# A change to a kernel

A Trainium2 kernel in Tile. Each change is traced through the code before it is run; then its result is given, and at the end why.

## The inputs

From the reference program:

~~~python
D_MODEL = 1024
BATCH = 1
SEQ = 256
DEPTH = 2
MLA_HEADS = 6
MLA_Q_RANK = 384
MLA_KV_RANK = 256
MLA_NOPE = 64
MLA_ROPE = 32
MLA_QK = MLA_NOPE + MLA_ROPE
MLA_V = 64
DIFF_HEADS = 4
DIFF_QK = 64
DIFF_V = 2 * DIFF_QK
GQA_HEADS = 6
GQA_KV_HEADS = 2
GQA_GROUP = GQA_HEADS // GQA_KV_HEADS
GQA_DIM = 64
GRID_W = 64
Q_BLOCK = 128
ROPE_THETA = 10000.0
EPS = 1e-6
FFN_HIDDEN = -(-(8 * D_MODEL) // (3 * 256)) * 256
IN_SIZES = [
    MLA_Q_RANK, MLA_KV_RANK, MLA_ROPE,
    DIFF_HEADS * 2 * DIFF_QK, DIFF_HEADS * 2 * DIFF_QK, DIFF_HEADS * DIFF_V,
    GQA_HEADS * GQA_DIM, GQA_KV_HEADS * GQA_DIM, GQA_KV_HEADS * GQA_DIM,
]
IN_WIDTH = sum(IN_SIZES)
IN_OFFSETS = [int(v) for v in np.cumsum(IN_SIZES)[:-1]]
MIX_WIDTH = MLA_HEADS * MLA_V + DIFF_HEADS * DIFF_V + GQA_HEADS * GQA_DIM
HEAD_DIM = 64
NA_HEADS = 8
NA_WIDTH = NA_HEADS * HEAD_DIM
NA_KH_MAX = 8
NA_KW = 16
NA_QCOLS = 16
NA_KCOLS = NA_QCOLS + NA_KW
SW_HEADS = 8
SW_KV_HEADS = 2
SW_WINDOW = 128
def setup_inputs(seed=0):
    out = dict(first_inputs(seed))
    for name, value in second_inputs(seed + 1).items():
        if name != "x":
            out[name + "_2"] = value
    return out
def setup_inputs(seed=0):
    import zlib
    import numpy as np
    out = dict(_drawn_inputs(seed))
    spreads = {}
    factors = {'mla_q_norm': 8.0,
     'mla_kv_norm': 8.0,
     'mla_q_gain': 8.0,
     'mla_k_gain': 8.0,
     'diff_q_gain': 4.109,
     'diff_k_gain': 3.832,
     'diff_out_gain': 4.325,
     'gqa_q_gain': 8.0,
     'gqa_k_gain': 8.0,
     'ffn_norm': 3.022,
     'emb_ln_g_2': 7.748,
     'emb_ln_b_2': 7.743,
     'b_gate_2': 34.288,
     'na_rpb_2': 8.0,
     'sw_sink_2': 64.0}
    for name, (base, spread) in spreads.items():
        noise = np.random.default_rng([zlib.crc32(name.encode()), seed]).standard_normal(out[name].shape)
        drawn = base * np.exp(spread * noise) if base else spread * noise
        out[name] = __import__('jax').numpy.asarray(drawn.astype(out[name].dtype))
    for name, factor in factors.items():
        out[name] = (out[name] * factor).astype(out[name].dtype)
    return out
~~~

## The kernel

This version passes the check below. Parts that the changes do not touch are left out, as marked.

~~~python
import math
from contextlib import ExitStack
import numpy as np
import concourse.bacc as bacc
import concourse.bass as bass
import concourse.tile as tile
from concourse import mybir
from concourse.bass_utils import run_bass_kernel_spmd
F32 = mybir.dt.float32
F32R = mybir.dt.float32r
I32 = mybir.dt.int32
AF = mybir.ActivationFunctionType
OP = mybir.AluOpType
AX = mybir.AxisListType.X
PSUM = bass.MemoryType.PSUM
D = 1024
L = 2
FF = 2816
FFE = 3584
NE = 8
EPS = 1e-6
LN_EPS = 1e-5
ALPHA = (2 * L) ** 0.25
NEG = -1e30
SLOTS = 128
# ... lines 26 to 47 left out
TABS = _o
CST_W = dict(ident=128, ltri=128, ones=128, iota=128, tie=64)
CST_O = {}
# ... lines 51 to 56 left out
UAHEAD = 9
W1 = (1.0, 0.75, 0.8, 1.0)
W2 = (1.12, 1.12)
class Feed:
    def __init__(self, nc, wsp, rings):
        self.nc, self.wsp, self.rings = nc, wsp, rings
        self.units, self.pieces = [], []
        self.raws, self.tiles = {}, {}
        self.nu = self.np = 0
    def plan(self, W, nk, c0, n, cap=1024, ring="r1", off=0):
# ... lines 67 to 70 left out
        for u in range(0, nk, kk):
            kn = min(kk, nk - u)
            self.units.append((W[u * 128:(u + kn) * 128, c0:c0 + n], kn, n, ring))
            for s in range(0, kn, sk):
                m = min(sk, kn - s)
                self.pieces.append((len(self.units) - 1, s, m, n))
                out.append((len(self.pieces) - 1, off + u + s, m))
        return out
    def load(self, upto):
        while self.nu < min(upto, len(self.units)):
            ap, kn, n, ring = self.units[self.nu]
            if ring not in self.rings:
                return
            raw = self.rings[ring].tile([128, kn, n], F32, name="raw", tag="raw")
            self.nc.sync.dma_start(raw, ap.rearrange("(k p) n -> p k n", p=128))
            self.raws[self.nu] = raw
            self.nu += 1
    def split(self, upto):
        while self.np < min(upto, len(self.pieces)):
            u, s, m, n = self.pieces[self.np]
            self.load(u + UAHEAD)
            if u not in self.raws:
                return
            raw = self.raws[u]
            hi = self.wsp.tile([128, m, n], F32R, name="whi", tag="whi")
            lo = self.wsp.tile([128, m, n], F32R, name="wlo", tag="wlo")
            self.nc.scalar.activation(hi, raw[:, s:s + m], AF.Copy)
            self.nc.vector.tensor_sub(lo, raw[:, s:s + m], hi.bitcast(F32))
# ... lines 99 to 103 left out
def drain(g):
    for _ in g:
        pass
class Fill:
    def __init__(self, gen):
        self.gen, self.spent, self.due, self.done, self.held = gen, 0.0, 0.0, set(), False
    def step(self):
# ... lines 111 to 115 left out
        if isinstance(c, str):
            self.done.add(c)
# ... lines 118 to 124 left out
        self.held = False
        self.due = max(self.due, self.spent)
    def drive(self, main, each):
        for _ in main:
# ... lines 129 to 131 left out
def build(tc, T, out, stop=None):
    with ExitStack() as ctx:
        _build(ctx, tc, T, out, stop)
def _build(ctx, tc, T, out, stop):
    nc = tc.nc
    V, S, P, G = nc.vector, nc.scalar, nc.tensor, nc.gpsimd
    cst = ctx.enter_context(tc.tile_pool(name="cst", bufs=1))
    ring = ctx.enter_context(tc.tile_pool(name="ring", bufs=5))
    wsp = ctx.enter_context(tc.tile_pool(name="wsp", bufs=5))
    sm = ctx.enter_context(tc.tile_pool(name="sm", bufs=4))
    rings = {"r1": ring}
    feed = Feed(nc, wsp, rings)
    X = cst.tile([128, 2, D], F32, name="X")
    xs = T["x"].rearrange("(t p) d -> p t d", p=128)
    nc.sync.dma_start(X[:, 0], xs[:, 0])
    cc = cst.tile([128, CSTS], F32, name="cc")
    S.dma_start(cc, T["cst"])
    nc.sync.dma_start(X[:, 1], xs[:, 1])
    C = {k: cc[:, CST_O[k]:CST_O[k] + w] for k, w in CST_W.items()}
    ident = C["ident"]
    cols = cst.tile([128, L, COLS], F32, name="cols")
    G.dma_start(cols, T["cols"])
    def col(l, k, i=0):
        o = COL_O[k] + i
        return cols[:, l, o:o + 1]
    def brow(dst, name, off, n):
        src = T[name]
        G.dma_start(dst, bass.AP(tensor=src.tensor, offset=src.offset + off, ap=[[0, 128], [1, n]]))
    rows = {}
    def row(l, k):
        return rows[l][:, ROW_O[k]:ROW_O[k] + ROW_W[k]]
    mhalf = cst.tile([128, 32], F32, name="mhalf")
    V.memset(mhalf, -0.5)
    def rsq(src, mul, add, name):
        shp = list(src.shape)
        n = int(np.prod(shp[1:]))
        t = sm.tile(shp, F32, name=name + "v", tag="rsqv")
        V.tensor_scalar(t, src, mul, add, op0=OP.mult, op1=OP.add)
        r = sm.tile(shp, F32, name=name, tag="rsqr")
        mh = mhalf[:, :n]
        if len(shp) == 3:
            mh = mh.rearrange("p (a b) -> p a b", a=shp[1])
        G.tensor_tensor(r, t, mh, op=OP.pow)
        return r
    def bc(ap, n):
        return ap[:, :, None].to_broadcast(list(ap.shape) + [n])
    def bc4(r, n):
        return r[:, :, :, None].to_broadcast(list(r.shape) + [n])
    def split_t(ps, hi, lo, g=None):
        if g is not None:
            S.activation(hi, ps, AF.Copy, scale=g)
            V.scalar_tensor_tensor(lo, ps, g, hi.bitcast(F32), op0=OP.mult, op1=OP.subtract)
        else:
# ... lines 185 to 196 stand in the diff
            return (act.tile([128, m, 256], F32R, name="th", tag="th", bufs=3),
                    act.tile([128, m, 256], F32R, name="tl", tag="tl", bufs=3))
        def xb_t(src, m, th, tl, t, g=None):
            ps = pp.tile([128, m, 128], F32, name="tps", tag="pp")
            for k in range(m):
                P.transpose(ps[:, k], src[:, k * 128:k * 128 + 128], ident)
            ts = slice(t * 128, t * 128 + 128)
            split_t(ps, th[:, :, ts], tl[:, :, ts], g)
        def xb(src, m, g=None):
            th, tl = tpair(m)
            for t in range(2):
                xb_t(src[:, t], m, th, tl, t, g)
            return th, tl
        def xgain(src, m, gain):
            th, tl = tpair(m)
            for k in range(m):
                ps = pp.tile([128, 256], F32, name="tps", tag="pp")
                for t in range(2):
                    P.transpose(ps[:, t * 128:t * 128 + 128], src[:, t, k * 128:k * 128 + 128], ident)
                split_t(ps, th[:, k], tl[:, k], gain(k))
            return th, tl
        def mm3(ps, xt, k, t, hi, lo, first, last):
            xh, xl = xt
            ts = slice(t * 128, t * 128 + 128)
            P.matmul(ps, xh[:, k, ts], hi, start=first, stop=False)
            P.matmul(ps, xh[:, k, ts], lo, start=False, stop=False)
            P.matmul(ps, xl[:, k, ts], hi, start=False, stop=last)
        def lin(xt, plan, n, evac, mid=None, at=8):
            nk = plan[-1][1] + plan[-1][2]
            cost = 6 * n / 2400
            ps = [pp.tile([128, n], F32, name="mmp", tag="pp") for _ in range(2)]
            if mid is None:
                for i, k0, m in plan:
                    hi, lo = feed.get(i)
                    for j in range(m):
                        k = k0 + j
                        for t in range(2):
                            mm3(ps[t], xt[k // 4], k % 4, t, hi[:, j], lo[:, j], k == 0, k == nk - 1)
# ... lines 235 to 238 left out
            for t in range(2):
                for i, k0, m in plan:
                    hi, lo = feed.get(i, plan[0][0] + 5)
                    for j in range(m):
# ... lines 243 to 245 left out
                        mm3(ps[t], xt()[k // 4], k % 4, t, hi[:, j], lo[:, j], k == 0, k == nk - 1)
# ... lines 247 to 250 left out
        def lin_t(xbs, plans, evac, mid=None, at=4, after=None, before=None):
            ps = [[pp.tile([128, 512], F32, name="mmp", tag="pp") for _ in range(2)] for _ in range(2)]
            nb = len(plans)
            def mm(i, xt, t, k, hi, lo, m):
                for j in range(2):
                    js = slice(j * 512, j * 512 + 512)
                    mm3(ps[j][t], xt, k, t, hi[:, 0, js], lo[:, 0, js], i == 0 and k == 0, i == nb - 1 and k == m - 1)
            nxt = xbs[0]()
            for i, plan in enumerate(plans):
                cur = nxt
                m = len(plan)
                if i < nb - 1 and not (i == 0 and mid):
                    for q, (p, k, _) in enumerate(plan):
                        hi, lo = feed.get(p)
# ... lines 265 to 270 left out
                for t in range(2):
                    for q, (p, k, _) in enumerate(plan):
                        hi, lo = feed.get(p, plan[0][0] + 5)
# ... lines 274 to 289 left out
        def headsq(src, nh, d, name):
            o = sm.tile([128, 2, nh], F32, name=name, tag="hssq")
            m = nh if nh * d <= 512 else nh // 2
            for h in range(0, nh, m):
                j = hd.tile([128, 2, m, d], F32, name="hsq", tag="big")
                S.activation(j, src[:, :, h:h + m], AF.Square)
                V.tensor_reduce(o[:, :, h:h + m], j, axis=AX, op=OP.add)
            return o
        class Norm:
            def __init__(self, i, gname=None, goff=0):
                self.i = i
                self.g = tok([128, D], "ng")
                self.r, self.xg, self.st = [None, None], [None, None], [None, None]
                if i is None:
                    brow(self.g, gname, goff, D)
                else:
                    self.b = tok([128, D], "nb_")
                    brow(self.g, "lnrows", i * 2 * D, D)
                    brow(self.b, "lnrows", (i * 2 + 1) * D, D)
            def part(self, t, j):
                js = slice(j * 512, j * 512 + 512)
                if self.i is None:
                    if j == 0:
                        self.xg[t] = tok([128, D], "xg")
                        self.st[t] = sm.tile([128, 2], F32, name="xss", tag="xss")
                    V.tensor_mul(self.xg[t][:, js], X[:, t, js], self.g[:, js])
                    junk = hd.tile([128, 512], F32, name="junk", tag="big")
                    S.activation(junk, X[:, t, js], AF.Square, accum_out=self.st[t][:, j:j + 1])
                else:
                    if j == 0:
                        self.st[t] = sm.tile([128, 2, 6], F32, name="st", bufs=2)
                    V.bn_stats(self.st[t][:, j], X[:, t, js])
            def norm(self, t):
                if self.i is None:
                    o = sm.tile([128, 1], F32, name="xs1", tag="xs1")
                    V.tensor_add(o, self.st[t][:, 0:1], self.st[t][:, 1:2])
                    self.r[t] = rsq(o, 1.0 / D, EPS, "rx")
                    return
                mv = sm.tile([128, 2], F32, name="mv", bufs=2)
                V.bn_aggr(mv, self.st[t])
                r = rsq(mv[:, 1:2], 1.0, LN_EPS, "lnr")
                for j in range(2):
                    js = slice(j * 512, j * 512 + 512)
                    V.scalar_tensor_tensor(X[:, t, js], X[:, t, js], mv[:, 0:1], self.g[:, js],
                                           op0=OP.subtract, op1=OP.mult)
                for j in range(2):
                    js = slice(j * 512, j * 512 + 512)
                    V.scalar_tensor_tensor(X[:, t, js], X[:, t, js], r, self.b[:, js], op0=OP.mult, op1=OP.add)
            def xpose(self, t):
                if t == 0:
                    self.xt = [tpair(4), tpair(4)]
                src = X[:, t] if self.i is not None else self.xg[t]
                for b in range(2):
                    xb_t(src[:, b * 512:b * 512 + 512], 4, *self.xt[b], t)
            def resid(self, j, t, ps):
                js = slice(j * 512, j * 512 + 512)
                V.tensor_add(X[:, t, js], ps, X[:, t, js])
                self.part(t, j)
            def resid2(self, j, t, ps):
                js = slice(j * 512, j * 512 + 512)
                V.scalar_tensor_tensor(X[:, t, js], X[:, t, js], ALPHA, ps, op0=OP.mult, op1=OP.add)
                self.part(t, j)
        def qkT(q, k=None, kcol=None):
            ps = pp.tile([128, 2, 256], F32, name="qtp", tag="pp")
            srcs = [q] if k is None else [q, k]
            n, w = len(srcs), q(0).shape[-1]
# ... lines 356 to 366 left out
        def scores(q, qi, k, ki, rows_):
            sp = pp.tile([128, 2, 256], F32, name="sps", tag="pp")
            for t in range(2):
                ts = slice(t * 128, t * 128 + 128)
# ... lines 371 to 374 left out
        def softmax_e(sp, sc):
            mx = sm.tile([128, 2], F32, name="mx")
# ... lines 377 to 380 left out
            den = sm.tile([128, 2], F32, name="den")
# ... lines 382 to 387 left out
        def softmax_b(sp, bias, sink=None):
            e = hd.tile([128, 2, 258], F32, name="E2", tag="E", bufs=4)
            mx = sm.tile([128, 2], F32, name="mx")
# ... lines 391 to 398 left out
            den = sm.tile([128, 2], F32, name="den")
# ... lines 400 to 456 left out
        def rope(dst, src, tbl, nh, ng, f, pair=False):
# ... lines 458 to 515 left out
        PM = plan_moe(feed, T)
        def ffn(N, plan, M, evac, rstd):
            h = [tok([128, 2, n], "h") for _, n in FC]
            up, down = plan
            def hb(k0, m):
                th, tl = tpair(m)
                for t in range(2):
# ... lines 523 to 526 left out
                    ts = slice(t * 128, t * 128 + 128)
# ... lines 528 to 530 left out
            for ci, (c0, n) in enumerate(FC):
# ... lines 532 to 539 left out
                if ci == 0:
                    drain(lin(lambda: N.xt, up[ci][0], n, evg, lambda: N.xpose(1), 4 if rstd else 8))
                else:
                    drain(lin(N.xt, up[ci][0], n, evg))
                if ci == len(FC) - 1:
                    x0 = xbs[0]()
                drain(lin(N.xt, up[ci][1], n, evu))
            drain(lin_t([lambda: x0] + xbs[1:], down, evac, after=M.norm, before=lambda: M.xpose(0)))
# ... lines 548 to 550 left out
        def layer1(l, N):
# ... lines 552 to 562 left out
            def small():
                lv = row(l, "lam").rearrange("p (a b d) -> p a b d", a=2, b=2)
                lp = sm.tile([128, 2, 64], F32, name="lp", bufs=1)
                V.tensor_mul(lp, lv[:, :, 0], lv[:, :, 1])
                ls = sm.tile([128, 2], F32, name="ls", bufs=1)
                V.tensor_reduce(ls, lp, axis=AX, op=OP.add)
                le = sm.tile([128, 2], F32, name="le", bufs=1)
                S.activation(le, ls, AF.Exp)
                V.tensor_sub(nlam, le[:, 1:2], le[:, 0:1])
                V.tensor_scalar(nlam, nlam, 1.0, -linit, op0=OP.mult, op1=OP.add)
                V.tensor_mul(mcol, col(l, "gq"), col(l, "gk"))
                V.tensor_scalar(dcol, col(l, "dout"), 1.0 - linit, None, op0=OP.mult)
# ... lines 575 to 581 left out
            drain(lin(lambda: N.xt, p["gq"], 384, ev(gq), lambda: N.xpose(1), 4 if l else 8))
            drain(lin(N.xt, p["gkv"], 256, ev(gkv)))
# ... lines 584 to 594 left out
            drain(lin(N.xt, p["cq"], 384, ev(cq)))
# ... lines 596 to 620 left out
            st = {}
# ... lines 622 to 691 left out
            def msm(h):
                return lambda o: softmax_e(scores(o, 0, o, 1, slice(0, 96)), st["sq"][h // 3][:, :, h % 3])
# ... lines 694 to 697 left out
            oss = sm.tile([128, 2, 4], F32, name="oss", bufs=1)
            def dqk(h):
                hs = slice(h * 128, h * 128 + 128)
                return lambda: qkT(lambda t: st["dq"][:, t, hs], lambda t: st["dk"][:, t, hs])
            def dsm(h):
                def f(o):
                    es = [softmax_e(scores(o, 0, o, 1, slice(m * 64, m * 64 + 64)),
                                    st["sdq"][:, :, h * 2 + m]) for m in range(2)]
                    (e0, r0), (e1, r1) = es
                    c1_ = sm.tile([128, 2], F32, name="c1_")
                    V.tensor_scalar(c1_, r1, nlam, None, op0=OP.mult)
                    for t in range(2):
                        V.tensor_scalar(e0[:, t], e0[:, t], r0[:, t:t + 1], None, op0=OP.mult)
                        V.scalar_tensor_tensor(e0[:, t], e1[:, t], c1_[:, t:t + 1], e0[:, t], op0=OP.mult, op1=OP.add)
                    return e0, None
                return f
            def dfin(h):
                mh = mixb[:, :, h * 128:h * 128 + 128]
                def f(o, _):
                    j = hd.tile([128, 2, 128], F32, name="oj", tag="PT")
                    for t in range(2):
                        S.activation(j[:, t], o[:, t], AF.Square, accum_out=oss[:, t, h:h + 1])
                    S.activation(mh, o, AF.Copy)
                    ro = rsq(oss[:, :, h], 1.0 / 128, EPS, "ro")
                    V.tensor_mul(mh, mh, bc(ro, 128))
                return f
            heads = [Head(dqk(h), dsm(h), lambda k, h=h: st["dv"][:, k, h * 128:h * 128 + 128], 128, dfin(h))
# ... lines 725 to 729 left out
            M = st["M"] = Norm(None, "ffn", l * D)
            drain(st["wo"])
            return M
        def mixer(l, N):
            p = P2[l]
            def evs(dst, sc=1.0):
                def f(t, ps):
                    S.activation(dst[:, t], ps, AF.Copy, scale=sc)
                return f
            sq = tok([128, 2, 4, 2, 64], "sqp")
            def evq(t, ps):
                S.activation(sq[:, t].rearrange("p i v d -> p v i d"), ps.rearrange("p (v i d) -> p v i d", v=2, i=4),
                             AF.Copy, scale=0.125)
            skv = tk2([128, 2, 256], "skv")
            nq, nk = tok([128, 2, 512], "nq"), tok([128, 2, 512], "nk")
            drain(lin(lambda: N.xt, p["sq"], 512, evq, lambda: N.xpose(1)))
            drain(lin(N.xt, p["skv"], 256, evs(skv)))
            swm = tk2([128, 2, 256], "swm")
            G.dma_start(swm, T["swm"])
            skr = act.tile([128, 2, 2, 64], F32, name="skr", tag="gkr")
            V.tensor_copy(skr, skv[:, :, :128].rearrange("p t (h d) -> p t h d", h=2))
            for src, nh in ((sq.rearrange("p t i v d -> p t (i v) d"), 8), (skr, 2)):
                a = src[:, :, :, :16]
                t1 = hd.tile([128, 2, nh, 16], F32, name="pr1", tag="big")
                t2 = hd.tile([128, 2, nh, 16], F32, name="pr2", tag="big")
                V.tensor_mul(t1, a, TB["sc"][:, :, None].to_broadcast([128, 2, nh, 16]))
                for hf in range(2):
                    V.tensor_mul(t2[:, :, :, hf * 8:hf * 8 + 8], src[:, :, :, 8 - hf * 8:16 - hf * 8],
                                 TB["ss"][:, :, None, hf * 8:hf * 8 + 8].to_broadcast([128, 2, nh, 8]))
                V.tensor_add(a, t1, t2)
            mixn, mixs = tok([128, 2, 512], "mixn"), tok([128, 2, 512], "mixs")
            gts = []
            def gates(c):
                bg = tk2([128, 512], "bg")
                brow(bg, "b_gate_2", l * 2048 + c * 512, 512)
                gt = tok([128, 2, 512], "gt")
                gts.append(gt)
                yield from lin(N.xt, p["g"][c], 512, lambda t, ps: V.tensor_add(gt[:, t], ps, bg))
            bx = {}
            def fill1():
                yield from lin(N.xt, p["nq"], 512, evs(nq, 0.125))
                yield from lin(N.xt, p["nk"], 512, evs(nk))
                yield "na"
                yield from lin(N.xt, p["nv"], 512, evs(nv))
# ... lines 774 to 781 left out
            for _ in range(3):
# ... lines 783 to 785 left out
            def fin(dst):
                return lambda o, rs: V.tensor_mul(dst, o, bc(rs, dst.shape[-1]))
            def sqk(i, v):
                def f():
                    if kT[0] is None:
                        kT[0] = qkT(lambda t: skr[:, t].rearrange("p h d -> p (h d)"))
                    if v == 0:
                        kT.append(qkT(lambda t: sq[:, t, i].rearrange("p v d -> p (v d)")))
                    return kT[-1]
                return f
            def ssm(h, v):
                return lambda o: softmax_b(scores(o, 0, kT[0], 0, slice(v * 64, v * 64 + 64)), swm,
                                           sink[:, l, h:h + 1])
# ... lines 799 to 801 left out
            nv = tok([128, 2, 512], "nv")
            fill.drive(pipe.run(heads), W2[0])
            qk = {}
            def nqk(pr, v):
                def f():
                    if v == 0:
                        ps_ = slice(pr * 128, pr * 128 + 128)
                        qk[pr] = qkT(lambda t: nq[:, t, ps_], lambda t: nk[:, t, ps_])
                    bias = hd.tile([128, 2, 256], F32, name="nab", tag="nab")
                    G.dma_start(bias, T["nab"][l, pr * 2 + v].rearrange("(t p) k -> p t k", p=128))
                    return qk[pr], bias
                return f
            def nsm(v):
                return lambda o: softmax_b(scores(o[0], 0, o[0], 1, slice(v * 64, v * 64 + 64)), o[1])
# ... lines 816 to 818 left out
            fill.until("na")
            fill.drive(pipe.run(heads[:4]), W2[1])
            fill.until("|nv")
            fill.drive(pipe.run(heads[4:]), W2[1])
            fill.drive(pipe.flush(), W2[1])
            while fill.step():
                pass
            for c in range(2, 4):
                S.activation(gts[c], gts[c], AF.Sigmoid)
            def ev_s(j, t, ps):
                V.tensor_mul(gts[2 + j][:, t], gts[2 + j][:, t], ps)
            def ev_n(j, t, ps):
                V.tensor_mul(gts[j][:, t], gts[j][:, t], ps)
                V.tensor_add(gts[j][:, t], gts[j][:, t], gts[2 + j][:, t])
            g = lin_t([lambda: bx["s"]], p["bs"], ev_s)
            for i, _ in enumerate(g):
                if i == 1:
                    bx["n"] = xb(mixn, 4)
                    if l == L - 1:
                        c2.close()
                        open_ring2()
                    for c in range(2):
                        S.activation(gts[c], gts[c], AF.Sigmoid)
            ut = [tpair(4) for _ in range(2)]
            def ux(b, t):
                xb_t(gts[b][:, t], 4, *ut[b], t)
            drain(lin_t([lambda: bx["n"]], p["bn"], ev_n, before=lambda: ux(0, 0)))
            def second():
                ux(1, 0)
                ux(1, 1)
                return ut[1]
            M = Norm(1 + 2 * l)
            drain(lin_t([lambda: ut[0], second], p["out"], M.resid2, mid=lambda: ux(0, 1), at=2, after=M.norm,
                        before=lambda: M.xpose(0)))
            return M
# ... lines 854 to 860 stand in the diff
        TB = {k: tab[:, :, TAB_O[k]:TAB_O[k] + w] for k, w in TAB_W.items()}
        sink = cst.tile([128, L, 8], F32, name="sink")
        brow(sink, "sink", 0, L * 8)
        for t in range(2):
            for j in range(2):
                N.part(t, j)
            N.norm(t)
        N.xpose(0)
        for l in range(L):
            M = layer1(l, N)
            N = Norm(None, "attn", D) if l == 0 else Norm(0)
            ffn(M, P1[l]["ffn"], N, N.resid, True)
            if stop == f"a{l}":
                return emit()
        if stop == "emb":
            N.xpose(1)
            return emit()
        for l in range(L):
            M = mixer(l, N)
            if stop == f"m{l}":
                M.xpose(1)
                return emit()
            if l == 0:
                N = Norm(2)
                ffn(M, P2[0]["ffn"], N, N.resid2, False)
# ... lines 886 to 942 stand in the diff
    Wg, Wu, Wd = T["moe_w_gate_2"], T["moe_w_up_2"], T["moe_w_down_2"]
    plans = {}
    n0 = len(feed.units)
# ... lines 946 to 952 stand in the diff
        plans["d", e, c] = plan(Wd[e, c * 512:c * 512 + 512], 4, 0, D)
    for i, (e, c) in enumerate(ORDER):
        plans["u", e, c] = [plan(W[e], 8, c * 512, 512) for W in (Wg, Wu)]
        if i:
# ... lines 957 to 1005 stand in the diff
                for t in range(2):
                    P.transpose(ps[:, j, t * 128:t * 128 + 128], Gm[:, t, j].bitcast(F32), ident)
            S.activation(GT, ps, AF.Copy)
            cs = mo.tile([128, 2], F32, name="cs", bufs=2)
            ps = pp.tile([128, 2], F32, name="csp", tag="pp")
            for j in range(2):
                for t in range(2):
                    P.matmul(ps[:, j:j + 1], Gm[:, t, j].bitcast(F32), comb[:, t, e0 + j:e0 + j + 1],
                             start=t == 0, stop=t == 1)
            V.tensor_copy(cs, ps)
            return xg, GT, cs
        disp = {}
# ... lines 1018 to 1024 stand in the diff
                for p, k0, m in plans["u", e, c][i]:
                    hi, lo = feed.get(p)
                    for j in range(m):
                        k = k0 + j
                        a, b = (x[k // 4][:, k % 4, o:o + SLOTS] for x in xg)
                        P.matmul(ps[:, i], a, hi[:, j], start=k == 0, stop=False)
                        P.matmul(ps[:, i], a, lo[:, j], start=False, stop=False)
                        P.matmul(ps[:, i], b, hi[:, j], start=False, stop=k == 7)
            sg = mo.tile([128, 512], F32, name="sg", bufs=2)
            S.activation(sg, ps[:, 0], AF.Silu)
            V.tensor_mul(sg, ps[:, 1], sg)
            return sg
        dn = {}
        def down(e, c, h):
            tp = pp.tile([128, 4, 128], F32, name="htp", tag="pp")
            for k in range(4):
                P.transpose(tp[:, k], h[:, k * 128:k * 128 + 128], ident)
            hh = mo.tile([128, 4, 128], F32R, name="hh", bufs=2)
            hl = mo.tile([128, 4, 128], F32R, name="hl", bufs=2)
            split_t(tp, hh, hl)
            if c == 0:
                dn[e] = dnp.tile([128, 2, 512], F32, name="dn")
            for p, k, _ in plans["d", e, c]:
                hi, lo = feed.get(p)
                st, sp = c == 0 and k == 0, c == NC - 1 and k == 3
                for j in range(2):
                    js = slice(j * 512, j * 512 + 512)
                    P.matmul(dn[e][:, j], hh[:, k], hi[:, 0, js], start=st, stop=False)
                    P.matmul(dn[e][:, j], hh[:, k], lo[:, 0, js], start=False, stop=False)
                    P.matmul(dn[e][:, j], hl[:, k], hi[:, 0, js], start=False, stop=sp)
            if c == NC - 1:
                _, GT, cs = disp[e // 2]
                yh = feed.wsp.tile([128, 2, 512], F32R, name="whi", tag="whi")
                yl = feed.wsp.tile([128, 2, 512], F32R, name="wlo", tag="wlo")
                for j in range(2):
                    split_t(dn[e][:, j], yh[:, j], yl[:, j], cs[:, e % 2:e % 2 + 1])
                for t in range(2):
                    g = GT[:, e % 2, t * 128:t * 128 + 128]
                    for j in range(2):
                        ps = pp.tile([128, 512], F32, name="yp", tag="pp")
                        P.matmul(ps, g, yh[:, j], start=True, stop=False)
                        P.matmul(ps, g, yl[:, j], start=False, stop=True)
                        V.tensor_add(Y[:, t, j * 512:j * 512 + 512], Y[:, t, j * 512:j * 512 + 512], ps)
# ... lines 1068 to 1100 stand in the diff
    c, s = np.cos(ang).astype(np.float32), np.sin(ang).astype(np.float32)
    return np.concatenate([c, c], 1), np.concatenate([-s, s], 1)
def _constants():
    p = np.arange(256)
    mc, ms = _rope_tab(p, 32, 10000.0)
    dc, ds = _rope_tab(p, 64, 10000.0)
    rc, rs = _rope_tab(p // 64, 32, 10000.0)
    cc, cs = _rope_tab(p % 64, 32, 10000.0)
    sc, ss = _rope_tab(p, 16, 500000.0)
    tab = np.concatenate([mc, ms, dc, ds, rc, cc, rs, cs, sc, ss], 1).astype(np.float32)
    tab = np.ascontiguousarray(tab.reshape(2, 128, TABS).transpose(1, 0, 2))
    i = np.arange(128)
    e = np.arange(NE)
    tie = np.broadcast_to((e[None, :] < e[:, None]).reshape(1, 64), (128, 64))
    cst = np.concatenate([np.eye(128), (i[:, None] < i[None, :]), np.ones((128, 128)),
                          np.broadcast_to(i[None], (128, 128)), tie], 1).astype(np.float32)
    q, k = p[:, None], p[None, :]
    swm = np.where(np.abs(q - k) <= 128, 0.0, NEG).astype(np.float32)
    swm = np.ascontiguousarray(swm.reshape(2, 128, 256).transpose(1, 0, 2))
    return tab, cst, swm
def _swap(a, f):
    n = a.shape[-1]
    return a.reshape(a.shape[:-1] + (n // (2 * f), 2, f))[..., ::-1, :].reshape(a.shape)
def _colmajor(a):
    n = a.shape[-1]
    m = -(-n // 128)
    b = np.zeros(a.shape[:-1] + (m * 128,), np.float32)
    b[..., :n] = a
    return np.moveaxis(b.reshape(a.shape[:-1] + (m, 128)), -1, 0)
def prepare(I):
    I = {k: np.asarray(v) for k, v in I.items()}
    tab, cst, swm = _constants()
    A = {}
    mq, mk = I["mla_q_gain"][:, 64:], I["mla_k_gain"][:, 64:]
    A["rows"] = np.concatenate([
        mq, _swap(mq, 16), mk, _swap(mk, 16),
# ... lines 1137 to 1139 left out
    A["sink"] = I["sw_sink_2"]
    pad = np.ones((L, 64), np.float32)
# ... lines 1142 to 1147 left out
    for l in range(L):
        lns += [(I["ln1_g_2"][l], I["ln1_b_2"][l]), (I["ln2_g_2"][l], I["ln2_b_2"][l])]
    A["lnrows"] = np.stack([np.stack(g) for g in lns])
# ... lines 1151 to 1154 left out
    st = np.clip(c - 8, 0, 48)
    ok = (c[None, :] >= st[:, None]) & (c[None, :] < st[:, None] + 16)
    A["nab"] = np.where(ok, I["na_rpb_2"][:, :, dr, dc], np.float32(NEG)).astype(np.float32)
    A["tab"], A["cst"], A["swm"] = tab, cst, swm
# ... lines 1159 to 1162 left out
    for k in ("ffn_w_gate_2", "ffn_w_up_2", "ffn_w_down_2", "moe_router_2", "moe_w_gate_2", "moe_w_up_2",
# ... lines 1164 to 1166 left out
def kernel(**inputs):
    A = prepare(inputs)
    nc = bacc.Bacc("TRN2", target_bir_lowering=False, num_devices=1)
    T = {k: nc.dram_tensor(f"{k}_dram", a.shape, mybir.dt.from_np(a.dtype), kind="ExternalInput").ap()
         for k, a in A.items()}
    out = nc.dram_tensor("out_0_dram", (256, D), F32, kind="ExternalOutput").ap()
    with tile.TileContext(nc) as tc:
        build(tc, T, out)
    res = run_bass_kernel_spmd(nc, [{f"{k}_dram": a for k, a in A.items()}], core_ids=[0])
    return res.results[0]["out_0_dram"].reshape(1, 256, D)
~~~

## The check

Each version is built for the chip and then run in the instruction-level simulator with its race detector on. The run must end, and the outputs must be finite and agree with the reference within bounds. A version can fail by a data race, a semaphore race, a deadlock, NaN or inf, wrong values, a read of memory that it has not written, or a refusal by the build. The simulator fills memory that was never written with NaN and refuses most reads of bytes that still belong to an earlier tile. Tile gives a tile its slot at its first write; tiles of one tag take their slots in the order in which the code first writes them, while other ready work may be reordered; a deadlock over slots is found when the kernel is built.

## Change 1, to the kernel above

~~~diff
--- before.py
+++ after.py
@@ -185,12 +185,14 @@
             S.activation(hi, ps, AF.Copy)
             V.tensor_sub(lo, ps, hi.bitcast(F32))
     with ExitStack() as c1:
-        act = c1.enter_context(tc.tile_pool(name="act", bufs=1))
+        tokp = c1.enter_context(tc.tile_pool(name="tokp", bufs=11))
+        c3 = c1.enter_context(ExitStack())
+        act = c3.enter_context(tc.tile_pool(name="act", bufs=1))
         c2 = c1.enter_context(ExitStack())
         hd = c2.enter_context(tc.tile_pool(name="hd", bufs=3, side="right"))
-        pp = c1.enter_context(tc.tile_pool(name="pp", bufs=8, space=PSUM))
+        pp = c3.enter_context(tc.tile_pool(name="pp", bufs=8, space=PSUM))
         def tok(shape, name):
-            return act.tile(shape, F32, name=name, tag="tok", bufs=11)
+            return tokp.tile(shape, F32, name=name, tag="tok")
         def tk2(shape, name):
             return act.tile(shape, F32, name=name, tag="tk2", bufs=5)
         def tpair(m):
@@ -854,7 +856,10 @@
         def emit():
             G.dma_start(out.rearrange("(t p) d -> p t d", p=128), X)
         def open_ring2():
-            rings["r2"] = ctx.enter_context(tc.tile_pool(name="ring2", bufs=5, side="right"))
+            rings["r2"] = c1.enter_context(tc.tile_pool(name="ring2", bufs=5, side="right"))
+        wr = cst.tile([128, 8, NE], F32, name="wr")
+        G.dma_start(wr, T["moe_router_2"].rearrange("(k p) e -> p k e", p=128))
+        C["wr"] = wr
         N = Norm(None, "attn", 0)
         tab = cst.tile([128, 2, TABS], F32, name="tab")
         G.dma_start(tab, T["tab"])
@@ -886,57 +891,7 @@
                 if stop == "b0":
                     N.xpose(1)
                     return emit()
-        M.xpose(1)
-        R = route(tc, nc, T, M.xt, C, cst, pp)
-    moe(ctx, tc, nc, T, out, X, R, C, sm, feed, split_t, rsq, PM)
-def route(tc, nc, T, xt, C, mo, pp):
-    V, S, P = nc.vector, nc.scalar, nc.tensor
-    wr = mo.tile([128, 8, NE], F32, name="wr")
-    S.dma_start(wr, T["moe_router_2"].rearrange("(k p) e -> p k e", p=128))
-    lp = pp.tile([128, 2, NE], F32, name="lgp", tag="pp")
-    for t in range(2):
-        ts = slice(t * 128, t * 128 + 128)
-        for k in range(8):
-            P.matmul(lp[:, t], xt[k // 4][0][:, k % 4, ts].bitcast(F32), wr[:, k], start=k == 0, stop=False)
-            P.matmul(lp[:, t], xt[k // 4][1][:, k % 4, ts].bitcast(F32), wr[:, k], start=False, stop=k == 7)
-    lg = mo.tile([128, 2, NE], F32, name="lg")
-    V.tensor_copy(lg, lp)
-    rank = mo.tile([128, 2, NE], F32, name="rank")
-    for t in range(2):
-        cmp = mo.tile([128, NE, NE], F32, name="cmp")
-        eq = mo.tile([128, NE, NE], F32, name="eq")
-        other = lg[:, t][:, None].to_broadcast([128, NE, NE])
-        mine = lg[:, t][:, :, None].to_broadcast([128, NE, NE])
-        V.tensor_tensor(cmp, other, mine, op=OP.is_gt)
-        V.tensor_tensor(eq, other, mine, op=OP.is_equal)
-        V.tensor_mul(eq, eq, C["tie"].rearrange("p (a b) -> p a b", a=NE))
-        V.tensor_add(cmp, cmp, eq)
-        V.tensor_reduce(rank[:, t], cmp, axis=AX, op=OP.add)
-    sel = mo.tile([128, 2, NE], F32, name="sel")
-    V.tensor_scalar(sel, rank, 1.5, None, op0=OP.is_lt)
-    mx = mo.tile([128, 2], F32, name="lmx")
-    V.tensor_reduce(mx, lg, axis=AX, op=OP.max)
-    comb = mo.tile([128, 2, NE], F32, name="comb")
-    V.tensor_sub(comb, lg, mx[:, :, None].to_broadcast([128, 2, NE]))
-    S.activation(comb, comb, AF.Exp)
-    V.tensor_mul(comb, comb, sel)
-    den = mo.tile([128, 2], F32, name="lden")
-    V.tensor_reduce(den, comb, axis=AX, op=OP.add)
-    V.reciprocal(den, den)
-    V.tensor_mul(comb, comb, den[:, :, None].to_broadcast([128, 2, NE]))
-    cp = pp.tile([128, 3, NE], F32, name="cntp", tag="pp")
-    P.matmul(cp[:, 0], C["ltri"], sel[:, 0], start=True, stop=True)
-    P.matmul(cp[:, 1], C["ones"], sel[:, 0], start=True, stop=False)
-    P.matmul(cp[:, 1], C["ltri"], sel[:, 1], start=False, stop=True)
-    P.matmul(cp[:, 2], C["ones"], sel[:, 0], start=True, stop=False)
-    P.matmul(cp[:, 2], C["ones"], sel[:, 1], start=False, stop=True)
-    pos = mo.tile([128, 3, NE], F32, name="pos")
-    V.tensor_copy(pos, cp)
-    cmax = mo.tile([128, 1], F32, name="cmax")
-    V.tensor_reduce(cmax, pos[:, 2], axis=AX, op=OP.max)
-    cmi = mo.tile([128, 1], I32, name="cmi")
-    V.tensor_copy(cmi, cmax)
-    return sel, comb, pos, cmi
+        moe(c1, c3, tc, T, out, X, M, C, cst, sm, tokp, tk2, act, pp, feed, split_t, rsq, PM)
 NC = FFE // 512
 ORDER = [(e, c) for e in range(NE) for c in range(NC)]
 def plan_moe(feed, T):
@@ -946,7 +901,7 @@
     def plan(W, nk, c0, n):
         out = []
         for k in range(0, nk, 2048 // n):
-            ring = "r2" if (len(feed.units) - n0) % 9 < 5 else "r3"
+            ring = "r2" if (len(feed.units) - n0) % 7 < 5 else "r3"
             out += feed.plan(W[k * 128:], 2048 // n, c0, n, 2048, ring, k)
         return out
     def down(e, c):
@@ -957,49 +912,113 @@
             down(*ORDER[i - 1])
     down(*ORDER[-1])
     return plans
-def moe(ctx, tc, nc, T, out, X, R, C, sm, feed, split_t, rsq, plans):
+def moe(ctx, c3, tc, T, out, X, M, C, cst, sm, tokp, tk2, act, pp, feed, split_t, rsq, plans):
+    nc = tc.nc
     V, S, P, G = nc.vector, nc.scalar, nc.tensor, nc.gpsimd
     ident = C["ident"]
-    sel, comb, pos, cmi = R
-    ring3 = ctx.enter_context(tc.tile_pool(name="ring3", bufs=4))
-    feed.rings["r3"] = ring3
+    def small(shape, name):
+        return cst.tile(shape, F32, name=name)
+    wh = cst.tile([128, 8, NE], F32R, name="wh")
+    wl = cst.tile([128, 8, NE], F32R, name="wl")
+    split_t(C["wr"], wh, wl)
+    Xs = [[tokp.tile([128, D], F32R, name="xs", tag="tok") for _ in range(2)] for _ in range(2)]
+    M.xpose(1)
+    for t in range(2):
+        S.activation(Xs[0][t], X[:, t], AF.Copy)
+    lt = pp.tile([NE, 256], F32, name="lgt", tag="pp")
+    for k in range(8):
+        xh, xl = (x[:, k % 4] for x in M.xt[k // 4])
+        P.matmul(lt, wh[:, k], xh, start=k == 0, stop=False)
+        P.matmul(lt, wh[:, k], xl, start=False, stop=False)
+        P.matmul(lt, wl[:, k], xh, start=False, stop=k == 7)
+    for t in range(2):
+        V.tensor_sub(Xs[1][t], X[:, t], Xs[0][t].bitcast(F32))
+    ls = cst.tile([NE, 256], F32, name="lgs")
+    S.activation(ls, lt, AF.Copy)
+    lp = pp.tile([128, 2, NE], F32, name="lgp", tag="pp")
+    for t in range(2):
+        P.transpose(lp[:, t], ls[:, t * 128:t * 128 + 128], ident[:NE, :NE])
+    lg = small([128, 2, NE], "lg")
+    V.tensor_copy(lg, lp)
+    cmp, eq = (tk2([128, 2, NE, NE], n) for n in ("cmp", "eq"))
+    other = lg[:, :, None, :].to_broadcast([128, 2, NE, NE])
+    mine = lg[:, :, :, None].to_broadcast([128, 2, NE, NE])
+    V.tensor_tensor(cmp, other, mine, op=OP.is_gt)
+    V.tensor_tensor(eq, other, mine, op=OP.is_equal)
+    V.tensor_mul(eq, eq, C["tie"].rearrange("p (a b) -> p a b", a=NE)[:, None].to_broadcast([128, 2, NE, NE]))
+    V.tensor_add(cmp, cmp, eq)
+    rank = small([128, 2, NE], "rank")
+    V.tensor_reduce(rank, cmp, axis=AX, op=OP.add)
+    sel = small([128, 2, NE], "sel")
+    V.tensor_scalar(sel, rank, 1.5, None, op0=OP.is_lt)
+    cp = pp.tile([128, 3, NE], F32, name="cntp", tag="pp")
+    P.matmul(cp[:, 0], C["ltri"], sel[:, 0], start=True, stop=True)
+    P.matmul(cp[:, 1], C["ones"], sel[:, 0], start=True, stop=False)
+    P.matmul(cp[:, 1], C["ltri"], sel[:, 1], start=False, stop=True)
+    P.matmul(cp[:, 2], C["ones"], sel[:, 0], start=True, stop=False)
+    P.matmul(cp[:, 2], C["ones"], sel[:, 1], start=False, stop=True)
+    pos = small([128, 3, NE], "pos")
+    V.tensor_copy(pos, cp)
+    comb = small([128, 2, NE], "comb")
+    cmi = cst.tile([128, 1], I32, name="cmi")
+    Y = X
+    def weights():
+        mx = small([128, 2], "lmx")
+        V.tensor_reduce(mx, lg, axis=AX, op=OP.max)
+        V.tensor_sub(comb, lg, mx[:, :, None].to_broadcast([128, 2, NE]))
+        S.activation(comb, comb, AF.Exp)
+        V.tensor_mul(comb, comb, sel)
+        den = small([128, 2], "lden")
+        V.tensor_reduce(den, comb, axis=AX, op=OP.add)
+        V.reciprocal(den, den)
+        V.tensor_mul(comb, comb, den[:, :, None].to_broadcast([128, 2, NE]))
+        cmax = small([128, 1], "cmax")
+        V.tensor_reduce(cmax, pos[:, 2], axis=AX, op=OP.max)
+        V.tensor_copy(cmi, cmax)
+        for t in range(2):
+            S.activation(Y[:, t], X[:, t], AF.Copy, scale=ALPHA)
     ring = feed.rings["r1"]
+    def onehot(Gm, e0, iota):
+        for j in range(2):
+            e = e0 + j
+            for t in range(2):
+                V.tensor_scalar(Gm[:, t, j], iota, pos[:, t, e:e + 1], sel[:, t, e:e + 1],
+                                op0=OP.is_equal, op1=OP.mult)
+    def gather(e0, Gm, pp):
+        pool, tag = (ring, "raw") if e0 % 4 else (tokp, "tok")
+        xg = [[pool.tile([128, 4, 2 * SLOTS], F32R, name="xg", tag=tag) for _ in range(2)] for _ in range(2)]
+        for i in range(2):
+            for k in range(0, 8, 2):
+                ps = pp.tile([128, 2, 256], F32, name="xgp", tag="pp")
+                for j in range(2):
+                    for t in range(2):
+                        P.matmul(ps[:, j], Xs[i][t][:, (k + j) * 128:(k + j) * 128 + 128],
+                                 Gm[:, t].rearrange("p e s -> p (e s)"), start=t == 0, stop=t == 1)
+                dst = xg[i][k // 4][:, k % 4:k % 4 + 2]
+                if k % 4:
+                    V.tensor_copy(dst, ps)
+                else:
+                    S.activation(dst, ps, AF.Copy)
+        return xg
+    Gm = act.tile([128, 2, 2, SLOTS], F32R, name="Gm", tag="tk2", bufs=5)
+    onehot(Gm, 0, C["iota"])
+    first = gather(0, Gm, pp)
+    c3.close()
+    feed.rings["r3"] = ctx.enter_context(tc.tile_pool(name="ring3", bufs=2))
+    feed.load(feed.nu + UAHEAD)
     mo = ctx.enter_context(tc.tile_pool(name="mo", bufs=1))
     gu = ctx.enter_context(tc.tile_pool(name="gu", bufs=2, space=PSUM))
     dnp = ctx.enter_context(tc.tile_pool(name="dnp", bufs=1, space=PSUM))
     pp = ctx.enter_context(tc.tile_pool(name="pp2", bufs=2, space=PSUM))
-    Xh = mo.tile([128, 2, D], F32R, name="Xh")
-    Xl = mo.tile([128, 2, D], F32R, name="Xl")
-    for t in range(2):
-        S.activation(Xh[:, t], X[:, t], AF.Copy)
-        V.tensor_sub(Xl[:, t], X[:, t], Xh[:, t].bitcast(F32))
-    Y = X
-    for t in range(2):
-        V.tensor_scalar(Y[:, t], X[:, t], ALPHA, None, op0=OP.mult)
     def experts(base):
         iota = C["iota"]
         if base:
             iota = mo.tile([128, SLOTS], F32, name="iota2")
             V.tensor_scalar(iota, C["iota"], float(base), None, op0=OP.add)
-        def dispatch(e0):
+        def dispatch(e0, got=None):
             Gm = mo.tile([128, 2, 2, SLOTS], F32R, name="Gm")
-            for j in range(2):
-                e = e0 + j
-                for t in range(2):
-                    V.tensor_scalar(Gm[:, t, j], iota, pos[:, t, e:e + 1], sel[:, t, e:e + 1],
-                                    op0=OP.is_equal, op1=OP.mult)
-            if e0 % 4:
-                xg = [[ring.tile([128, 4, 2 * SLOTS], F32R, name="xg", tag="raw") for _ in range(2)] for _ in range(2)]
-            else:
-                xg = [[mo.tile([128, 4, 2 * SLOTS], F32R, name="xg", bufs=4) for _ in range(2)] for _ in range(2)]
-            for src, dst, eng in ((Xh, xg[0], 0), (Xl, xg[1], 1)):
-                for k in range(0, 8, 2):
-                    ps = pp.tile([128, 2, 256], F32, name="xgp", tag="pp")
-                    for j in range(2):
-                        for t in range(2):
-                            P.matmul(ps[:, j], src[:, t, (k + j) * 128:(k + j) * 128 + 128],
-                                     Gm[:, t].rearrange("p e s -> p (e s)"), start=t == 0, stop=t == 1)
-                    S.activation(dst[k // 4][:, k % 4:k % 4 + 2], ps, AF.Copy)
+            onehot(Gm, e0, iota)
+            xg = got or gather(e0, Gm, pp)
             GT = mo.tile([128, 2, 256], F32R, name="GT", bufs=2)
             ps = pp.tile([128, 2, 256], F32, name="gtp", tag="pp")
             for j in range(2):
@@ -1018,7 +1037,7 @@
         if base:
             plans.update(plan_moe(feed, T))
         def up(e, c):
-            xg, _, _ = disp[e // 2]
+            xg = disp[e // 2][0]
             o = (e % 2) * SLOTS
             ps = gu.tile([128, 2, 512], F32, name="gup")
             for i in range(2):
@@ -1068,33 +1087,42 @@
         pend = None
         for e, c in ORDER:
             if e == 0 and c == 0:
-                disp[0] = dispatch(0)
+                disp[0] = (first,) if not base else dispatch(0)
             if e % 2 and c == NC - 2 and e < NE - 1:
                 disp[e // 2 + 1] = dispatch(e + 1)
             h = up(e, c)
+            if not base and e == 0 and c == 0:
+                weights()
+                disp[0] = dispatch(0, first)
             if pend is not None:
                 down(*pend)
             pend = (e, c, h)
+        if not base:
+            for j in range(2):
+                gb.append(mo.tile([128, D], F32, name="gb") if j else tokp.tile([128, D], F32, name="gb", tag="tok"))
+                src = T["lnrows"]
+                S.dma_start(gb[j], bass.AP(tensor=src.tensor, offset=src.offset + (8 + j) * D,
+                                           ap=[[0, 128], [1, D]]))
         down(*pend)
+    gb = []
     experts(0)
     rv = nc.values_load(cmi[0:1, 0:1], min_val=0, max_val=256)
     with tc.If(rv > SLOTS):
         experts(SLOTS)
-    mv = sm.tile([128, 2, 2], F32, name="mv", bufs=2)
     for t in range(2):
         st = sm.tile([128, 2, 6], F32, name="st", bufs=2)
         for j in range(2):
             V.bn_stats(st[:, j], Y[:, t, j * 512:j * 512 + 512])
-        V.bn_aggr(mv[:, t], st)
-    r = rsq(mv[:, :, 1], 1.0, LN_EPS, "lnr")
-    gb = mo.tile([128, 2, D], F32, name="gb2", tag="Xh")
-    src = T["lnrows"]
-    S.dma_start(gb, bass.AP(tensor=src.tensor, offset=src.offset + 4 * 2 * D, ap=[[0, 128], [1, 2 * D]]))
-    for t in range(2):
-        V.tensor_scalar(Y[:, t], Y[:, t], mv[:, t, 0:1], r[:, t:t + 1], op0=OP.subtract, op1=OP.mult)
-        V.tensor_mul(Y[:, t], Y[:, t], gb[:, 0])
-        V.tensor_add(Y[:, t], Y[:, t], gb[:, 1])
-        nc.sync.dma_start(out[t * 128:t * 128 + 128], Y[:, t])
+        mv = sm.tile([128, 2], F32, name="mv", bufs=2)
+        V.bn_aggr(mv, st)
+        r = rsq(mv[:, 1:2], 1.0, LN_EPS, "lnr")
+        for j in range(2):
+            js = slice(j * 512, j * 512 + 512)
+            V.scalar_tensor_tensor(Y[:, t, js], Y[:, t, js], mv[:, 0:1], gb[0][:, js], op0=OP.subtract, op1=OP.mult)
+        for j in range(2):
+            js = slice(j * 512, j * 512 + 512)
+            V.scalar_tensor_tensor(Y[:, t, js], Y[:, t, js], r, gb[1][:, js], op0=OP.mult, op1=OP.add)
+            nc.sync.dma_start(out[t * 128:t * 128 + 128, js], Y[:, t, js])
 def _rope_tab(pos, dim, theta):
     inv = (1.0 / (np.float32(theta) ** (np.arange(0, dim, 2, dtype=np.float32) / np.float32(dim)))).astype(np.float32)
     ang = pos.astype(np.float32)[:, None] * inv[None, :]
~~~

### Trace

1. The diff, hunk by hunk.
- Hunk 1: tag `tok` moves to new pool `tokp` (11 slots, in `c1`). `act` and PSUM `pp` move into `c3`, which can close early.
- Hunk 2: `ring2` moves from `ctx` to `c1`. `wr` is loaded early by `G.dma_start` into `cst`.
- Hunk 3: `route` is removed. `moe` runs inside `c1`.
- Hunk 4: the unit split changes from 5+4 of 9 to 5+2 of 7 (`r2`/`r3`).
- Hunk 5: new router (`wh`, `wl`, `lt` [8,256], `ls`, `lp`), `Xs` in `tok`, `cmp`/`eq`/first `Gm` in `tk2`, `weights`, `gather`, `c3.close()`, `ring3` with 2 slots, `feed.load`.
- Hunk 6: `disp[..][0]`.
- Hunk 7: deferred `weights()` and `dispatch(0, first)`, `gb` loads, final LayerNorm per half.

2. Router operands. `lt` is 8 partitions × 1 KiB, one bank. `start=k == 0` opens the group and `stop` falls on the last of 24 matmuls. The products are wh·xh + wh·xl + wl·xh, both operands F32R as in `mm3`. `wh[:, k]` is [128,8] stationary and `xh` is [128,256] moving, giving [8,256]. `split_t(C["wr"], wh, wl)` has an SBUF source, and both inputs of the subtraction start at partition 0. The transpose takes `ls[:, t*128:...]` [8,128] with `ident[:8,:8]` into `lp[:, t]` [128,8] fp32. Per the Trainium skill, "PSUM — Partial Sum Buffer", a start flag clears written-bits and leaves data, so `lp[:, 0]` survives the second transpose.

3. Ranking. `other` and `mine` are [128,2,8,8], three free dims, 512 B. `tie[a,b] = b < a` broadcasts over t, and the reduce over the last axis gives [128,2,8]. The `cp` matmuls are unchanged.

4. Does `Y = ALPHA·X` overwrite X before its readers? The readers in `moe` are `M.xpose(1)`, the `Xs[0]` copies and `V.tensor_sub(Xs[1][t], X[:, t], ...)`. All are written before `weights()`, which is first called after `up(0,0)`. The first add into `Y` is in `down` at `c == NC - 1`, far later. `experts(SLOTS)` gathers from `Xs`, not X, so it sees unscaled data.

5. `comb` and `cmi`: `weights()` writes both, under `not base and e == 0 and c == 0`. `dispatch(0, first)` reads `comb` on the next line. `values_load(cmi...)` follows `experts(0)`. `up(0,0)` indexes `disp[0][0]` of the 1-tuple `(first,)`. The 3-tuple that `down` unpacks is in place before any `down`.

6. Lifetime across `c3.close()`. `first` uses `e0 % 4 == 0`, so its tiles are in `tokp`. `Xs` are in `tokp`, and `lg`, `sel`, `pos` are in `cst`. The `act` copy of `Gm` is last read in `gather`, and `dispatch` rebuilds `Gm` in `mo` for `GT` and `cs`. `M.xt` is last read by the `lt` matmuls. The final norm reads `gb`, not `M.g`. Inside `experts`, `pp` is rebound to `pp2` before any call. No read of a `c3` tile is printed after the close.

7. Pool order. Left side: cst, ring, wsp, sm, tokp, act; `act` is on top when it closes. Right side: `hd` closes through `c2.close()`, then `ring2` opens. PSUM after the close: `gu` 2×2 banks, `dnp` 2, `pp2` 2×1, total 8, and the 8 banks of `pp` are freed first.

8. `tok` slots (11, 4 KiB each: [128,1024] fp32 and [128,4,256]).
- At `moe` entry: `M.g`, `M.b` end with `M.norm`, and `gts` end with `ux`. Xs 4 + xg 4 = 8.
- `dispatch(4)` at (e=3, c=5): +4 would be 12, but `first` was last read at `up(1,6)`, so 8 are live.
- `gb[0]` after `up(7,6)`: Xs 4 + gb 1 = 5, since xg of pair 4–5 is finished.
- Inside the `If`: `dispatch(0)` gives 5+4 = 9. `dispatch(4)` follows the release of the earlier four, so 9 again. Slots come from a free pool, so the long-lived `Xs` do not block the rotation.

9. `gather` writes. For i, k in 0,2,4,6: destination `xg[i][k//4][:, k%4:k%4+2]` covers rows 0:2 (ScalarE) and 2:4 (VectorE) of each tile, so all 4 rows are written. `ps` is 2×256×4 = 2048 B, one bank, with the j=0 group finished before j=1 starts. New operand: `V.tensor_copy` from PSUM fp32 into an F32R tile. VectorE may read PSUM, and F32R is a 4-byte output in SBUF. On F32R outputs of `tensor_copy` specifically, the Trainium skill does not say; this stays an open refusal risk.

10. Feed rings. MoE units are [128,kn,n] with kn·n = 2048, 8 KiB. In flight: 5+2 = 7 slots against `UAHEAD = 9`. Could a load for unit u+8 deadlock? It waits on the sync queue for a slot, which is freed by the split of an earlier unit on ScalarE and VectorE. That split depends only on earlier loads and on `wsp` slots freed by earlier matmuls. With period 7, the third r3 unit (index 12) reuses a slot of index 5 or 6, which is earlier in queue order. No cycle forms. The sync queue carries no other DMA until the output stores, and `gb` goes through `S.dma_start`.

11. `feed.load(feed.nu + UAHEAD)` issues r3 units that were held back by `if ring not in self.rings: return`. Their consumers are all later `up`/`down` calls that need nothing from the sync queue beyond those loads. In the `If` pass, `plan_moe` recomputes `n0` and plans new units. 336 units would come from 56·(2+2+2) = 336, all consumed in `experts(0)`, so no raw tile is live across the branch.

12. SBUF per partition in the MoE phase, in KiB:
- ring 20, wsp 40 (tags 4 KiB × 5 × 2), tokp 44, ring2 40, ring3 16.
- `mo`: Gm 2, GT 4, sg 4, hh/hl 8, gb 4, iota2 0.5, total about 22.5.
- Sum 182.5.
- Old phase: ring 20, wsp 40, ring2 40, ring3 32, mo 16+16+18.5 = 50.5; sum 182.5.
The totals match, and `cst` grows by about 1.5 KiB (`wh`, `wl`, `ls`) while losing 0.5 (`cmp`, `eq`). The old peak also included `act` with 44 KiB tok + 24 th/tl + tk2 beside ring2, which exceeds this. That phase is unchanged apart from about 1 KiB of `cst`. Sizes of `cols`, `rows`, `sm` are left out, so the total cannot be formed.

13. Final norm. `lnrows` rows: embedding 0–1, layer 0 rows 2–5, layer 1 rows 6–9. `(8 + j) * D` selects ln2 gain and bias of layer 1, equal to the old `4*2*D`. The arithmetic ((Y−mean)·g)·r + b matches the formula. The statistics for t are taken before the in-place writes. Both halves of both t are stored. `gb` is appended before `down(*pend)` and defined before `experts(0)` is called.

14. Weighing. No certain fault was found. Open risks in order of meeting: a build refusal over about 1 KiB of extra `cst` or the F32R `tensor_copy`, then a slot deadlock in `tok` or `ring3` around the `If`. The riskiest new access is the deferred in-place scaling of X, closed by `weights()` standing after both `Xs` writes and before `dispatch(0, first)`. The forecast is a pass.

Verdict before the run: it passes the check (chance of passing: 66 in 100).

### Result

The version deadlocked.

~~~text
DeadlockException: Deadlock detected!
Tile xg_20502 (needed by I-20494, BassTileConditionalBlock from kernel.py::1110) is waiting for a slot of tag 'tok' of pool 'tokp' (bufs=11); only 5 of that tag's slots are held (by gb_20413, xs_11792, xs_11793, xs_11794, xs_11795), but this control-flow block can't start until as many are free as its body uses.
If the tiles on a line above must be live at the same time, raise bufs= for their tag or give some of them another tag.
  line 1201, in kernel: with tile.TileContext(nc) as tc:
~~~

## Trying a fix

The message has five `tok` slots held by `gb` and four `xs`, so 6 of 11 are free before the conditional block. Its body, `experts(SLOTS)`, calls `gather` from `tokp` for `e0` 0 and 4, four `xg` tiles each: 8 tiles. Step 8 credited the release of the first four, but, as the message puts it, this block can't start until as many slots are free as its body uses, and the refusal at 6 fits a count of 8, not 4. `Xs` is read in the block and `gb` after it, so neither frees its slot. The change set this off by putting `xg`, `Xs` and `gb` under one tag. A repair must cut the body to at most 6 tiles; moving `gb` alone leaves 7 free. Rewriting pair 0's tiles for `e0 == 4` needs four and no space. `xg` under `raw` meets no slot held outside.

~~~diff
--- before.py
+++ after.py
@@ -985,7 +985,7 @@
                 V.tensor_scalar(Gm[:, t, j], iota, pos[:, t, e:e + 1], sel[:, t, e:e + 1],
                                 op0=OP.is_equal, op1=OP.mult)
-    def gather(e0, Gm, pp):
+    def gather(e0, Gm, pp, kept=None):
         pool, tag = (ring, "raw") if e0 % 4 else (tokp, "tok")
-        xg = [[pool.tile([128, 4, 2 * SLOTS], F32R, name="xg", tag=tag) for _ in range(2)] for _ in range(2)]
+        xg = kept or [[pool.tile([128, 4, 2 * SLOTS], F32R, name="xg", tag=tag) for _ in range(2)] for _ in range(2)]
         for i in range(2):
             for k in range(0, 8, 2):
@@ -1019,5 +1019,5 @@
             Gm = mo.tile([128, 2, 2, SLOTS], F32R, name="Gm")
             onehot(Gm, e0, iota)
-            xg = got or gather(e0, Gm, pp)
+            xg = got or gather(e0, Gm, pp, disp[0][0] if base and e0 == 4 else None)
             GT = mo.tile([128, 2, 256], F32R, name="GT", bufs=2)
             ps = pp.tile([128, 2, 256], F32, name="gtp", tag="pp")
~~~

The body now creates four `tok` tiles, so 5 + 4 = 9 fit in 11. The rewrite for `e0 == 4` follows the last reads in `up(1, 6)`, and Tile orders a write after reads. No space is added. What remains is a later fault hidden by the deadlock, in the shortened `ring3` or the new router values; that weighs more than the reuse. A pass is likely. Chance of passing: 84 in 100.

The patched version passed the check.

The pass confirms that four body tiles fit beside the held ones; the patched version was not run on a chip. It cures the fault for the check. It gives up separate buffers for pair 4 in the conditional pass alone. "A repair must cut the body to at most 6 tiles" is false: freeing slots could also serve. The refusal shows only a demand above 6, so moving `gb[0]` into `mo`, leaving 7 free, was not ruled out.

## Why change 1 failed

The deciding rule is, as the message puts it, that this control-flow block can't start until as many slots are free as its body uses. The release inside the body that step 8 counted on did not bring that number down to the six that were free.

The kernel before the change ran the same eight body tiles on `name="xg", bufs=4`, with no tile of that tag live across the branch. What protected it was a private tag, empty at the block. Its norm rows, under `tag="Xh"`, were a tile of another tag. How the demand is counted is not printed, so eight tiles in the body do not by themselves prove a demand of eight.

On a chip. The build stops while the instructions are being ordered, so no program exists and nothing reaches a chip.

The trace in hindsight. Step 8 reached the place and closed it wrongly: "Inside the `If`: `dispatch(0)` gives 5+4 = 9. `dispatch(4)` follows the release of the earlier four, so 9 again." It counted the five holders correctly, then treated the tiles inside the block as in straight-line code. Its closing sentence, that the long-lived `Xs` do not block the rotation, does not hold at the `If`, where all four count among the holders.

The sign was in the diff: `xg` left a tag of its own for one shared with tiles that outlive the block. Step 11 checked for tiles live across the branch only for feed units. Step 14 listed "a slot deadlock in `tok` or `ring3` around the `If`" but placed it second in order of meeting, and forecast a pass.

The patched version keeps `ring3` at two slots and passes. The 336 units and both 182.5 KiB sums recount correctly. Step 12's claim that the earlier phase "exceeds this" is not borne out by the printed tiles: ring 20, wsp 40, tok 44, th/tl 24, tk2 10, gkr 1 and ring2 40 come to 179 KiB, and the rest of `act` is left out.

To carry over. When a change makes tiles inside a `tc.If` body share a tag with outer tiles, list the tiles of that tag held at block entry: those written before it that are still read or written inside the block or after it. Compare the free slots with what the body as a whole needs, not with its peak in program order.
